# A change to a kernel

A Trainium2 kernel in Tile for eight cores. Each change is traced through the code before it is run; then its result is given, and at the end why.

## The inputs

From the reference program:

~~~python
D_MODEL = 1024
BATCH = 1
SEQ = 2048
DEPTH = 1
GRID_W = 64
CTX_LEN = 256
N_MIXERS = 3
N_ATTN_LAYERS = len(range(0, DEPTH, N_MIXERS))
N_LRU_LAYERS = len(range(1, DEPTH, N_MIXERS))
N_CONV_LAYERS = len(range(2, DEPTH, N_MIXERS))
HEAD_DIM = 64
N_HEADS = D_MODEL // HEAD_DIM
N_KV_HEADS = 4
GROUP = N_HEADS // N_KV_HEADS
WINDOW = 128
BLOCK = 128
ROPE_BASE = 10000.0
D_RNN = D_MODEL
LRU_BLOCK_W = 256
N_LRU_BLOCKS = D_RNN // LRU_BLOCK_W
LRU_CONV_W = 4
LRU_CONV_PAD = (LRU_CONV_W // 2, LRU_CONV_W - 1 - LRU_CONV_W // 2)
LRU_C = 8.0
CONV_K = 31
CONV_PAD = (CONV_K // 2, CONV_K // 2)
N_EXPERTS = 16
D_FF_EXPERT = 2 * D_MODEL
EC_CAPACITY_FACTOR = 2
DEEPNORM_ALPHA = (2 * DEPTH) ** 0.25
DEEPNORM_BETA = (8 * DEPTH) ** -0.25
LN_EPS = 1e-5
NEG_INF = -1e30
kernel_name = "hybrid_interleaved_diffusion_trunk"
~~~

The reference program's inputs, by name, type and shape, before any split over the cores:

~~~text
x: bfloat16 [1, 2048, 1024]
c: bfloat16 [1, 1024]
ctx: bfloat16 [1, 256, 1024]
c_ctx: bfloat16 [1024]
ada_w: bfloat16 [1, 1024, 6144]
ada_b: bfloat16 [1, 6144]
ln1_g: bfloat16 [1, 1024]
ln1_b: bfloat16 [1, 1024]
ln2_g: bfloat16 [1, 1024]
ln2_b: bfloat16 [1, 1024]
attn_w_qkv: bfloat16 [1, 1024, 1536]
attn_sink: bfloat16 [1, 16]
attn_w_o: bfloat16 [1, 1024, 1024]
lru_w_in: bfloat16 [0, 1024, 2048]
lru_conv_w: bfloat16 [0, 4, 1024]
lru_conv_b: bfloat16 [0, 1024]
lru_gate_a_w: bfloat16 [0, 2, 4, 256, 256]
lru_gate_a_b: bfloat16 [0, 2, 1024]
lru_gate_x_w: bfloat16 [0, 2, 4, 256, 256]
lru_gate_x_b: bfloat16 [0, 2, 1024]
lru_lambda: bfloat16 [0, 2, 1024]
lru_w_out: bfloat16 [0, 1024, 1024]
conv_w_in: bfloat16 [0, 1024, 2048]
conv_b_in: bfloat16 [0, 2048]
conv_dw_w: bfloat16 [0, 31, 1024]
conv_dw_b: bfloat16 [0, 1024]
conv_ln_g: bfloat16 [0, 1024]
conv_ln_b: bfloat16 [0, 1024]
conv_w_out: bfloat16 [0, 1024, 1024]
conv_b_out: bfloat16 [0, 1024]
moe_router: bfloat16 [1, 1024, 16]
moe_w1: bfloat16 [1, 16, 1024, 2048]
moe_w3: bfloat16 [1, 16, 1024, 2048]
moe_w2: bfloat16 [1, 16, 2048, 1024]
~~~

## The kernel

This version passes the check below. Parts that the changes do not touch are left out, as marked.

~~~python
import contextlib
import numpy as np
import concourse.bass as bass
from concourse import mybir
from concourse.replica_groups import get_cc_xor_peer_info
BF = mybir.dt.bfloat16
F32 = mybir.dt.float32
U32 = mybir.dt.uint32
I32 = mybir.dt.int32
ALU = mybir.AluOpType
ACT = mybir.ActivationFunctionType
AX = mybir.AxisListType
ET = mybir.EngineType
ALL = [list(range(8))]
MESH = ("core_a", "core_b", "hbm")
ALPHA = 2.0 ** 0.25
# ... lines 17 to 41 left out
        m[b, :, 256:384] = np.where((k >= q) & (b > 0), 0, -1e30)
        m[b, :, 512:640] = np.where((k <= q) & (b < 15), 0, -1e30)
    return _bf(m.reshape(2048, 640))
def _consts_bf():
    p = np.arange(128)
    ident = np.eye(128)
    ones = np.ones((128, 128))
    tri = (p[:, None] <= p[None, :]).astype(np.float32)
    iota = np.broadcast_to(p, (128, 128))
    blk = (p[:, None] // 64 == p[None, :] // 64).astype(np.float32)
    e6 = (p[:, None] // 3 == p[None, :] // 64).astype(np.float32)
    pcol = np.broadcast_to(p[:, None], (128, 32))
    gcol = np.broadcast_to(np.arange(16)[None, :, None], (128, 16, 2)).reshape(128, 32)
    return _bf(np.concatenate([ident, ones, tri, iota, blk, e6, pcol, gcol], axis=1))
def _consts_f32():
    p = np.arange(128)
    j = p % 64
    thr0 = np.where(j == 0, 0.0, 2.0 ** (j - 64.0))
    sel2 = np.stack([p == 0, p == 64], axis=1)
    return np.ascontiguousarray(
        np.concatenate([np.ones((128, 128)), sel2, j[:, None], thr0[:, None]], axis=1).astype(np.float32)
    )
def kernel(tc, ins, outs):
    nc = tc.nc
# ... lines 66 to 80 stand in the diff
            mybir.DependencyInfo(mybir.DependencyClass.NoSync, mybir.DependencyReason.DATA), reason="order",
        )
    with (
        tc.tile_pool(name="keep", bufs=1) as keep,
        tc.tile_pool(name="wts", bufs=6) as wpool,
        tc.tile_pool(name="dr", bufs=1, space=bass.MemoryType.DRAM) as dram,
    ):
        cb = keep.tile([128, 832], BF, name="cb")
        cf = keep.tile([128, 132], F32, name="cf")
        ident, ones, tri, iota, blk = (cb[:, i * 128:(i + 1) * 128] for i in range(5))
        e6 = cb[0:6, 640:768]
# ... lines 92 to 97 stand in the diff
        g2r = keep.tile([128, 1024], F32, name="g2r")
        l1g = keep.tile([128, 1024], BF, name="l1g")
        l1b = keep.tile([128, 1024], BF, name="l1b")
        l2g = keep.tile([128, 1024], BF, name="l2g")
        l2b = keep.tile([128, 1024], BF, name="l2b")
        x2 = keep.tile([128, 2, 1024], BF, name="x2")
        aff = keep.tile([128, 8, 2, 2], F32, name="aff")
        a48 = keep.tile([128, 2, 16, 3], BF, name="a48")
        ares = keep.tile([128, 2, 2, 16], F32, name="ares")
        hb = keep.tile([48, 2, 128], BF, name="hb")
        rt = keep.tile([128, 8, 16], BF, name="rt")
        zt = keep.tile([128, 256], BF, name="zt")
        pw = keep.tile([128, 1], F32, name="pw")
        def load_expert(e):
            lst = {}
            last = None
            for c in range(4):
                for nm in ("moe_w1", "moe_w3"):
                    t = wpool.tile([128, 8, 512], BF, name="wt", tag="wt")
                    nc.sync.dma_start(
                        out=t[:], in_=ins[nm][0, e, :, c * 512:(c + 1) * 512].rearrange("(k p) f -> p k f", p=128)
                    )
                    lst[nm, c] = t
            for c in range(4):
                t = wpool.tile([128, 4, 1024], BF, name="wt", tag="wt")
                last = nc.sync.dma_start(
                    out=t[:], in_=ins["moe_w2"][0, e, c * 512:(c + 1) * 512, :].rearrange("(k p) d -> p k d", p=128)
                )
                lst["moe_w2", c] = t
            return lst, last
        with (
            tc.tile_pool(name="att", bufs=1) as at,
            tc.tile_pool(name="attw", bufs=2) as aw,
            tc.tile_pool(name="psS", bufs=2, space=bass.MemoryType.PSUM) as psS,
            tc.tile_pool(name="psP", bufs=2, space=bass.MemoryType.PSUM) as psP,
            tc.tile_pool(name="psO", bufs=2, space=bass.MemoryType.PSUM) as psO,
            contextlib.ExitStack() as es_,
# ... lines 135 to 185 stand in the diff
            ccol = ea.tile([128, 18], F32, name="ccol")
            V.tensor_copy(ccol[:], cps[:])
            th = ea.tile([128, 16], F32, name="th")
            S.activation(th[:], ccol[:, 0:16], ACT.Tanh, scale=0.5)
            V.tensor_scalar(th[:], th[:], 0.5, 0.5, op0=ALU.mult, op1=ALU.add)
            scol = ea.tile([128, 2, 8], BF, name="scol")
            V.tensor_mul(scol[:].rearrange("p c k -> p (c k)"), th[:], ccol[:, 0:16])
            mps = psO.tile([128, 2, 2], F32, name="mps", tag="op")
            for j in range(2):
                for k in range(8):
# ... lines 196 to 219 stand in the diff
                V.tensor_tensor(ta[:], ps3, cosb, op=ALU.mult)
# ... lines 221 to 269 stand in the diff
                        op=ALU.add,
                    )
                    tq = psP.tile([128, 4, 128], BF, name="tq", tag="pt")
                    for i in range(4):
                        PE.transpose(tq[:, i, :], qr[:, i].rearrange("p s d -> p (s d)"), ident)
                    V.tensor_copy(qz[0:64, b, h * 8:h * 8 + 4, :], tq[0:64])
                    S.copy(qz[64:128, b, h * 8 + 4:h * 8 + 8, :], tq[64:128])
            rp = psO.tile([1, 512], F32, name="rp", tag="op")
            for k in range(8):
                PE.matmul(rp[:], scol[:, 0, k:k + 1], adaw2[:, k].rearrange("p j f -> p (j f)"), start=k == 0, stop=k == 7)
            mrow = ea.tile([1, 4, 128], F32, name="mrow")
            V.tensor_tensor(mrow[:], rp[:].rearrange("p (j f) -> p j f", j=4), brow[:], op=ALU.add)
            V.tensor_scalar(mrow[:, 2, :], mrow[:, 2, :], 1.0, None, op0=ALU.add)
            with tc.collective(replica_groups=ALL, shared_outs=[rows_d[:]], sems=1) as cc:
                (r,) = cc.sems
                cc.remote_dma_broadcast_einops(rows_d[:], mrow[:], remote_sem=r, repeat="R o j f -> S j (R o) f")
                cc.wait_inc(r, 16, acquire=[rows_d[:]])
            g1r = at.tile([128, 1024], F32, name="g1r")
            A2 = at.tile([128, 1024], F32, name="A2")
            B2 = at.tile([128, 1024], F32, name="B2")
            for j, t in ((0, g1r), (2, A2), (1, B2), (3, g2r)):
                nc.sync.dma_start(out=t[:], in_=rows_d[j:j + 1].rearrange("j r f -> j (r f)").to_broadcast([128, 1024]))
            es_.close()
            G.tensor_tensor(rr1[:, 0, :], l1b[:], A2[:], op=ALU.mult)
            G.tensor_tensor(B2[:], B2[:], rr1[:, 0, :], op=ALU.add)
# ... lines 295 to 358 stand in the diff
                ve = aw.tile([128, 1], F32, name="ve", tag="ve")
                V.tensor_scalar(ve[:], mv[:, 1:2], EPS, None, op0=ALU.add)
                G.tensor_tensor(rstd, ve[:], pw[:], op=ALU.pow)
                lp = psO.tile([128, 16], F32, name="lp", tag="op")
                x2T = aw.tile([128, 8, 128], BF, name="x2T", tag="x2T")
# ... lines 364 to 371 stand in the diff
                    S.copy(x2T[:, n * 4:n * 4 + 4, :], xp[:])
                    for k in range(n * 4, n * 4 + 4):
                        PE.matmul(lp[:], x2T[:, k, :], rt[:, k, :], start=k == 0, stop=k == 7)
                lm = aw.tile([128, 1], F32, name="lm", tag="lm")
                V.tensor_reduce(lm[:], lp[:], AX.X, ALU.max, negate=True)
                ls = aw.tile([128, 1], F32, name="ls", tag="ls")
                ex = aw.tile([128, 16], F32, name="ex", tag="ex")
                S.activation(ex[:], lp[:], ACT.Exp, bias=lm[:], accum_out=ls[:])
                V.reciprocal(ls[:], ls[:])
                af = aw.tile([128, 16], F32, name="af", tag="af")
                V.tensor_scalar(af[:], ex[:], ls[:], None, op0=ALU.mult)
                V.tensor_copy(a48[:, b, :, 0], af[:])
                V.tensor_tensor(ares[:, b, 0], af[:], a48[:, b, :, 0], op=ALU.subtract)
                V.tensor_copy(a48[:, b, :, 1], ares[:, b, 0])
                V.tensor_tensor(a48[:, b, :, 2], ares[:, b, 0], a48[:, b, :, 1], op=ALU.subtract)
                S.copy(aff[:, :, b, :], af[:].rearrange("p (s e) -> p s e", e=2))
                hp_ = psO.tile([48, 128], BF, name="hp_", tag="op")
                PE.transpose(hp_[:], a48[:, b].rearrange("p e c -> p (e c)"), ident)
                V.tensor_copy(hb[:, b, :], hp_[:])
        with tc.tile_pool(name="moe", bufs=1) as mo, tc.tile_pool(name="moew", bufs=2) as mw:
            vals = mo.tile([128, 16, 2], F32, name="vals")
            hv = mo.tile([6, 8, 256], BF, name="hv")
            vv = vals[:].rearrange("p (r a) e -> p r (a e)", r=8)
            with tc.collective(replica_groups=ALL, shared_outs=[vals[:], hv[:], agd[:]], sems=3) as cc:
                s0, s1, s2 = cc.sems
                cc.remote_dma_broadcast_einops(hv[:], hb[:].rearrange("q b t -> q (b t)"), remote_sem=s0, rearrange="R (S q) t -> S q R t")
                cc.remote_dma_broadcast_einops(vv, aff[:].rearrange("p s a e -> p s (a e)"), remote_sem=s1, rearrange="R p S f -> S p R f")
                cc.remote_dma_broadcast_einops(agd[:], x2[:], remote_sem=s2, repeat="R p a d -> S (R a p) d", sizes={"a": 2, "p": 128})
                cc.wait_inc(s0, 16, acquire=[hv[:]])
                cc.wait_inc(s1, 16, acquire=[vals[:]])
                cc.wait_inc(s2, 16, acquire=[agd[:]])
# ... lines 403 to 405 left out
            onesf, sel2, jcol, thr0 = cf[:, 0:128], cf[:, 128:130], cf[:, 130:131], cf[:, 131:132]
            with tc.tile_pool(name="psV", bufs=1, space=bass.MemoryType.PSUM) as psV, tc.tile_pool(
                name="psT", bufs=1, space=bass.MemoryType.PSUM
            ) as psT:
# ... lines 410 to 412 left out
                for i in range(4):
                    PE.matmul((vbd, vba)[i // 2][:, (i % 2) * 512:(i % 2) * 512 + 512], e6, hvf[:, i * 512:(i + 1) * 512], start=True, stop=True)
# ... lines 415 to 417 left out
                def count(thr):
                    cd = mw.tile([128, 1], F32, name="cd", tag="cd")
                    ca = mw.tile([128, 1], F32, name="ca", tag="ca")
                    V.tensor_scalar(jd[:], vbd[:], thr, 0.0, op0=ALU.is_ge, op1=ALU.add, accum_out=cd[:])
                    S.activation(ja[:], vba[:], ACT.Sign, bias=thr, scale=-1.0, accum_out=ca[:])
                    v = mw.tile([128, 1], F32, name="v", tag="v")
                    V.scalar_tensor_tensor(v[:], ca[:], -0.5, cd[:], op0=ALU.mult, op1=ALU.add)
                    ind = mw.tile([128, 1], BF, name="ind", tag="ind")
                    V.tensor_scalar(ind[:], v[:], CAP - 0.75 - NA / 2.0, None, op0=ALU.is_ge)
                    n = psT.tile([128, 1], F32, name="n", tag="n")
                    PE.matmul(n[:], blk, ind[:], start=True, stop=True)
                    return n
                n = count(thr0)
# ... lines 431 to 435 left out
                V.tensor_scalar(lbits[:], n[:], 62.0, 8388608.0, op0=ALU.add, op1=ALU.mult)
                lof = lbits[:].bitcast(F32)
                thr = mw.tile([128, 1], F32, name="thr", tag="thr")
                for s in range(NREF):
                    V.tensor_scalar(wk[:, s:s + 1], lof, 64.0 ** -(s + 1), None, op0=ALU.mult)
                    V.tensor_tensor(jw[:, s:s + 1], wk[:, s:s + 1], jcol, op=ALU.mult)
                    if s == 0:
                        V.scalar_tensor_tensor(lo[:], n[:], 1.5, lof, op0=ALU.is_ge, op1=ALU.mult)
                        V.tensor_tensor(thr[:], lo[:], jw[:, 0:1], op=ALU.add)
                for s in range(NREF):
                    V.tensor_tensor(lw[:], lo[:], wk[:, s:s + 1], op=ALU.subtract)
                    if s + 1 < NREF:
                        base = mw.tile([128, 1], F32, name="base", tag="base")
                        V.tensor_tensor(base[:], lw[:], jw[:, s + 1:s + 2], op=ALU.add)
                    n = count(thr[:])
                    if s + 1 < NREF:
                        thr = mw.tile([128, 1], F32, name="thr", tag="thr")
                        V.scalar_tensor_tensor(thr[:], n[:], wk[:, s:s + 1], base[:], op0=ALU.mult, op1=ALU.add)
                    V.scalar_tensor_tensor(lo[:], n[:], wk[:, s:s + 1], lw[:], op0=ALU.mult, op1=ALU.add)
                l2_ = mo.tile([128, 2], F32, name="l2_")
                V.tensor_scalar(l2_[:], sel2, lo[:], None, op0=ALU.mult)
                lp2 = psT.tile([128, 2], F32, name="lp2", tag="n")
                PE.matmul(lp2[:], onesf, l2_[:], start=True, stop=True)
                sel = mo.tile([128, 16, 2], BF, name="sel")
                V.tensor_tensor(sel[:], vals[:], lp2[:].unsqueeze(1).to_broadcast([128, 16, 2]), op=ALU.is_ge)
                pp = psT.tile([128, 2, 32], F32, name="pp", tag="pp")
                self_ = sel[:].rearrange("p g e -> p (g e)")
                PE.matmul(pp[:, 1, :], ones, self_, start=True, stop=True)
                PE.matmul(pp[:, 0, :], tri, self_, start=True, stop=True)
# ... lines 465 to 467 left out
                for e in range(2):
                    V.tensor_tensor_scan(cum[:, :, e], cf[:, 0:16], tot[:, :, e], 0.0, op0=ALU.mult, op1=ALU.add)
                V.tensor_tensor(cum[:], cum[:], tot[:], op=ALU.subtract)
                pos = mo.tile([128, 16, 2], F32, name="pos")
                posf = pos[:].rearrange("p g e -> p (g e)")
                V.tensor_tensor(posf, pp[:, 0, :], cum[:].rearrange("p g e -> p (g e)"), op=ALU.add)
                V.tensor_tensor(pos[:], pos[:], sel[:], op=ALU.mult)
# ... lines 475 to 477 left out
                V.scalar_tensor_tensor(pos[:], hm[:, :, :, 1], -128.0, pos[:], op0=ALU.mult, op1=ALU.add)
                V.tensor_scalar(posf, posf, -1.0, None, op0=ALU.add)
# ... lines 480 to 482 left out
                G.tensor_copy(info[:, :, :, 0], cb[:, 768:800].rearrange("p (g e) -> p g e", e=2))
                G.tensor_copy(info[:, :, :, 1], cb[:, 800:832].rearrange("p (g e) -> p g e", e=2))
                G.tensor_copy(info[:, :, :, 2], vals[:])
                G.tensor_tensor(res[:, 0], vals[:], info[:, :, :, 2], op=ALU.subtract)
                G.tensor_copy(info[:, :, :, 3], res[:, 0])
                G.tensor_tensor(info[:, :, :, 4], res[:, 0], info[:, :, :, 3], op=ALU.subtract)
                V.tensor_tensor(
                    inf2[:].rearrange("p g e h c -> p (g e) h c"),
                    info[:].rearrange("p g e c -> p (g e) c").unsqueeze(2).to_broadcast([128, 32, 2, 5]),
                    hm[:].rearrange("p g e h -> p (g e) h").unsqueeze(3).to_broadcast([128, 32, 2, 5]),
                    op=ALU.mult,
                )
                for e in range(2):
# ... lines 496 to 499 left out
                    for g in range(16):
                        PE.matmul(ip[:].rearrange("p h c -> p (h c)"), oh[:, g, :], inf2[:, g, e].rearrange("p h c -> p (h c)"), start=g == 0, stop=g == 15)
                    ipc = mo.tile([128, 2, 5], F32, name="ipc%d" % e)
                    V.tensor_copy(ipc[:], ip[:])
                    V.scalar_tensor_tensor(idx[:, e, :], ipc[:, :, 1], 128.0, ipc[:, :, 0], op0=ALU.mult, op1=ALU.add)
                    V.tensor_tensor(gate[:, e, :], ipc[:, :, 2], ipc[:, :, 3], op=ALU.add)
                    V.tensor_tensor(gate[:, e, :], gate[:, e, :], ipc[:, :, 4], op=ALU.add)
            with (
                contextlib.ExitStack() as es_,
                tc.tile_pool(name="psH", bufs=2, space=bass.MemoryType.PSUM) as psH,
                tc.tile_pool(name="psX", bufs=2, space=bass.MemoryType.PSUM) as psX,
                tc.tile_pool(name="psY", bufs=2, space=bass.MemoryType.PSUM) as psY,
            ):
# ... lines 513 to 515 left out
                for e in range(2):
                    xgT = mo.tile([128, 8, 256], BF, name="xgT%d" % e)
                    for hf in range(2):
                        xg = mw.tile([128, 1024], BF, name="xg", tag="xg")
                        G.indirect_dma_start(
                            out=xg[:], out_offset=None, in_=agd[:],
                            in_offset=bass.IndirectOffsetOnAxis(ap=idx[:, e, hf:hf + 1], axis=0),
                        )
                        xp = psX.tile([128, 8, 128], BF, name="xp", tag="xp")
                        for k in range(8):
                            PE.transpose(xp[:, k, :], xg[:, k * 128:(k + 1) * 128], ident)
                        V.tensor_copy(xgT[:, :, hf * 128:(hf + 1) * 128], xp[:])
                    xgTs.append(xgT)
                for e in range(2):
# ... lines 530 to 532 left out
                    for f in range(16):
                        c, fo = f // 4, (f % 4) * 128
                        hp = psH.tile([128, 2, 256], F32, name="hp", tag="hp")
                        for i, nm_ in enumerate(("moe_w1", "moe_w3")):
                            for k in range(8):
                                PE.matmul(hp[:, i, :], w[nm_, c][:, k, fo:fo + 128], xgT[:, k, :], start=k == 0, stop=k == 7)
                        sl_ = mw.tile([128, 256], F32, name="sl_", tag="sl_")
                        S.activation(sl_[:], hp[:, 0, :], ACT.Silu)
                        hm_i = V.tensor_tensor(hid[:, f, :], hp[:, 1, :], sl_[:], op=ALU.mult)
                        if e == 0 and f in (2, 3):
                            b = f - 2
                            i1 = V.tensor_scalar(rr1[:, b, :], rr1[:, b, :], mvk[:, b, 0:1], rsk[:, b:b + 1], op0=ALU.subtract, op1=ALU.mult)
                            order(i1, hm_i)
                            V.scalar_tensor_tensor(rr1[:, b, :], rr1[:, b, :], ALPHA, l1g[:], op0=ALU.mult, op1=ALU.mult)
                            V.scalar_tensor_tensor(rr1[:, b, :], l1b[:], ALPHA, rr1[:, b, :], op0=ALU.mult, op1=ALU.add)
                    if e == 1:
                        cc = es_.enter_context(tc.collective(replica_groups=ALL, shared_outs=[c_[:] for c_ in comb] + [full[0][:], full[1][:]], sems=8))
                    yt = mo.tile([128, 2, 1024], BF, name="yt%d" % e)
                    for i, (a_, b_) in enumerate(PIECES):
                        W = b_ - a_
                        for a in range(2):
                            yp = psY.tile([128, 512], F32, name="yp", tag="yp")
                            for f in range(16):
                                PE.matmul(yp[:, 0:W], hid[:, f, a * 128:(a + 1) * 128], w["moe_w2", f // 4][:, f % 4, a_:b_], start=f == 0, stop=f == 15)
                            V.scalar_tensor_tensor(yt[:, a, a_:b_], yp[:, 0:W], gate[:, e, a:a + 1], g2r[:, a_:b_], op0=ALU.mult, op1=ALU.mult)
                            kw = dict(compute_op=ALU.add) if e else {}
                            G.indirect_dma_start(
                                out=dense[i][:], out_offset=bass.IndirectOffsetOnAxis(ap=idx[:, e, a:a + 1], axis=0),
                                in_=yt[:, a, a_:b_], in_offset=None, **kw,
                            )
                        if e == 1:
                            cc.remote_dma_broadcast_einops(comb[i][:], dense[i][:], remote_sem=cc.sems[i], rearrange="R (S a p) d -> S p R a d", sizes={"a": 2, "p": 128})
                for i in range(len(PIECES)):
                    cc.wait_inc(cc.sems[i], 16, acquire=[comb[i][:]])
                rr = [rr1[:, a, :] for a in range(2)]
                st = [mo.tile([128, len(PIECES), 6], F32, name="st%d" % a) for a in range(2)]
                xo = [mo.tile([128, 1024], BF, name="xo%d" % a) for a in range(2)]
                for i, (a_, b_) in enumerate(PIECES):
                    W = b_ - a_
                    for a in range(2):
                        fp = psY.tile([128, 512], F32, name="fp", tag="yp")
                        for k in range(8):
                            PE.matmul(fp[:, 0:W], ident, comb[i][:, k, a, :], start=k == 0, stop=k == 7)
                        V.tensor_tensor(rr[a][:, a_:b_], fp[:, 0:W], rr1[:, a, a_:b_], op=ALU.add)
                        V.bn_stats(st[a][:, i, :], rr[a][:, a_:b_])
                        if i + 1 == len(PIECES):
                            mv = mo.tile([128, 2], F32, name="mv2%d" % a)
                            V.bn_aggr(mv[:], st[a][:].rearrange("p a b -> p (a b)"))
                            rstd = mo.tile([128, 1], F32, name="rstd2%d" % a)
                            V.tensor_scalar(rstd[:], mv[:, 1:2], EPS, None, op0=ALU.add)
                            G.tensor_tensor(rstd[:], rstd[:], pw[:], op=ALU.pow)
                            V.scalar_tensor_tensor(rr[a], rr[a], mv[:, 0:1], l2g[:], op0=ALU.subtract, op1=ALU.mult)
                            V.scalar_tensor_tensor(xo[a][:], rr[a], rstd[:], l2b[:], op0=ALU.mult, op1=ALU.add)
                ov = out[0].rearrange("(r a p) d -> p r a d", p=128, a=2)
                for arm in tc.SwitchCoreId([ET.Pool, ET.SP], n=128):
                    r = arm.logical % 8
                    if r == 0:
                        tot_ = sum(bin(get_cc_xor_peer_info(arm.logical + k, k).peer_dma_mask).count("1") for k in range(1, 8))
                        for a in range(2):
                            nc.sync.dma_start(out=ov[:, 0, a, :], in_=xo[a][:])
                            for q in range(2):
                                ps_ = slice(q * 64, q * 64 + 64)
                                cc.wait_inc(cc.sems[4 + a * 2 + q], tot_, acquire=[full[a][ps_]])
                                nc.sync.dma_start(out=ov[ps_, 1:8, a, :], in_=full[a][ps_, 1:8, :])
                    else:
                        p = get_cc_xor_peer_info(arm.logical, r)
                        for a in range(2):
                            for q in range(2):
                                ps_ = slice(q * 64, q * 64 + 64)
                                cc.remote_dma(
                                    full[a][ps_, r, :], xo[a][ps_, :], remote_sem=cc.sems[4 + a * 2 + q],
                                    pid=p.peer_pid, routing_id=p.peer_routing_id, dma_engine_mask=p.peer_dma_mask,
                                )
                es_.close()
~~~

## The check

Each version is built for the chip and then run in the instruction-level simulator with its race detector on. The run must end, and the outputs must be finite and agree with the reference within bounds. A version can fail by a data race, a semaphore race, a deadlock, NaN or inf, wrong values, a read of memory that it has not written, or a refusal by the build. The simulator fills memory that was never written with NaN and refuses most reads of bytes that still belong to an earlier tile. Tile gives a tile its slot at its first write; tiles of one tag take their slots in the order in which the code first writes them, while other ready work may be reordered; a deadlock over slots is found when the kernel is built.

## Change 1, to the kernel above

~~~diff
--- before.py
+++ after.py
@@ -66,15 +66,18 @@
     out = outs[0]
     V, S, G, PE = nc.vector, nc.scalar, nc.gpsimd, nc.tensor
     pid = nc.sync.partition_id()
-    off_prev = (pid * 256 + 1920) % 2048
     off_own = pid * 256
-    off_next = (pid * 256 + 256) % 2048
     d_rope = nc.inline_tensor(_rope_table(), name="c_rope")
     d_mask = nc.inline_tensor(_mask_table(), name="c_mask")
     d_cb = nc.inline_tensor(_consts_bf(), name="c_bf")
     d_cf = nc.inline_tensor(_consts_f32(), name="c_f32")
     x = ins["x"][0]
     ctx = ins["ctx"][0]
+    def after(later, earlier):
+        tc.add_manual_dep(
+            later.ins, earlier.ins.name,
+            mybir.DependencyInfo(mybir.DependencyClass.Sync, mybir.DependencyReason.DATA), reason="after",
+        )
     def order(later, earlier):
         tc.add_manual_dep(
             later.ins, earlier.ins.name,
@@ -92,6 +95,7 @@
         agd = dram.tile([2048, 1024], BF, name="agd")
         dense = [dram.tile([2048, b_ - a_], BF, name="dense%d" % i) for i, (a_, b_) in enumerate(PIECES)]
         rows_d = dram.tile([4, 8, 128], F32, name="rows_d")
+        vcd = dram.tile([256, 260], BF, name="vcd")
         rr1 = keep.tile([128, 2, 1024], F32, name="rr1")
         mvk = keep.tile([128, 2, 2], F32, name="mvk")
         rsk = keep.tile([128, 2], F32, name="rsk")
@@ -135,51 +139,29 @@
         ):
             ea = es_.enter_context(tc.tile_pool(name="early", bufs=1))
             ew = es_.enter_context(tc.tile_pool(name="earlyw", bufs=2))
-            adv = ins["ada_w"][0].rearrange("(k p) (j r f) -> p k j r f", p=128, j=6, r=8)
             crow = ea.tile([18, 128], BF, name="crow")
             nc.scalar.dma_start(out=crow[0:8, :], in_=ins["c"][0].rearrange("(k p) -> k p", p=128))
             nc.scalar.dma_start(out=crow[8:16, :], in_=ins["c_ctx"].rearrange("(k p) -> k p", p=128))
-            adab = ins["ada_b"][0].rearrange("(j r f) -> j r f", j=6, r=8)
+            nc.scalar.dma_start(out=cb[:, 0:128], in_=d_cb[:, 0:128])
             adaw1 = ea.tile([128, 8, 2, 128], BF, name="adaw1")
             for j in range(2):
                 nc.sync.dma_start(out=adaw1[:, :, j, :], in_=ins["ada_w"][0][:, bass.ds(pid * 128 + j * 1024, 128)].rearrange("(k p) f -> p k f", p=128))
-            nc.scalar.dma_start(out=cb[:], in_=d_cb[:, :])
             nc.sync.dma_start(out=crow[16:18, :], in_=ins["ada_b"][0].rearrange("(j f) -> j f", j=6)[0:2, bass.ds(pid * 128, 128)])
             xt = at.tile([128, 2, 1024], BF, name="xt")
-            xc = wpool.tile([128, 4, 1024], BF, name="wt", tag="wt")
-            xtiles = [xc[:, 0, :], xc[:, 1, :], xc[:, 2, :], xt[:, 0, :], xt[:, 1, :], xc[:, 3, :]]
+            xc = ea.tile([32, 1024], BF, name="xc")
             nc.sync.dma_start(out=xt[:], in_=x[bass.ds(off_own, 256), :].rearrange("(a p) d -> p a d", p=128))
-            nc.scalar.dma_start(out=xc[:, 0:2, :], in_=ctx.rearrange("(a p) d -> p a d", p=128))
-            nc.sync.dma_start(out=xc[:, 2, :], in_=x[bass.ds(off_prev, 128), :])
-            nc.sync.dma_start(out=xc[:, 3, :], in_=x[bass.ds(off_next, 128), :])
+            nc.sync.dma_start(out=xc[:], in_=ctx[bass.ds(pid * 32, 32), :])
             wqt = [wpool.tile([128, 8, 512], BF, name="wt", tag="wt") for _ in range(3)]
             wqs = ins["attn_w_qkv"][0].rearrange("(k p) f -> p k f", p=128)
-            nc.sync.dma_start(out=wqt[2][:], in_=wqs[:, :, 1024:1536])
-            rope = ea.tile([128, 4, 128], F32, name="rope")
-            nc.sync.dma_start(out=rope[:, 0, :], in_=d_rope[bass.ds(off_prev, 128), :])
-            nc.sync.dma_start(out=rope[:, 1:3, :], in_=d_rope[bass.ds(off_own, 256), :].rearrange("(a p) d -> p a d", p=128))
-            nc.sync.dma_start(out=rope[:, 3, :], in_=d_rope[bass.ds(off_next, 128), :])
-            for h in range(2):
-                nc.sync.dma_start(out=wqt[h][:], in_=wqs[:, :, h * 512:(h + 1) * 512])
-            mask = at.tile([128, 2, 640], BF, name="mask")
-            nc.sync.dma_start(out=mask[:], in_=d_mask[bass.ds(off_own, 256), :].rearrange("(a p) d -> p a d", p=128))
-            sinkb = at.tile([128, 16], BF, name="sinkb")
-            nc.sync.dma_start(out=sinkb[:], in_=ins["attn_sink"][0:1, :].to_broadcast([128, 16]))
-            adaw2 = wpool.tile([128, 8, 4, 128], BF, name="wt", tag="wt")
-            for j in range(4):
-                nc.sync.dma_start(out=adaw2[:, :, j, :], in_=ins["ada_w"][0][:, bass.ds(pid * 128 + (j + 2) * 1024, 128)].rearrange("(k p) f -> p k f", p=128))
-            brow = ea.tile([1, 4, 128], BF, name="brow")
-            nc.sync.dma_start(out=brow[:], in_=ins["ada_b"][0:1, :].rearrange("o (j f) -> o j f", j=6)[:, 2:6, bass.ds(pid * 128, 128)])
-            wo = at.tile([128, 8, 1024], BF, name="wo")
-            nc.sync.dma_start(out=wo[:], in_=ins["attn_w_o"][0].rearrange("(k p) f -> p k f", p=128))
-            for nm, t in (("ln1_g", l1g), ("ln1_b", l1b), ("ln2_g", l2g), ("ln2_b", l2b)):
-                nc.sync.dma_start(out=t[:], in_=ins[nm][0:1, :].to_broadcast([128, 1024]))
-            nc.sync.dma_start(out=rt[:], in_=ins["moe_router"][0].rearrange("(k p) e -> p k e", p=128))
-            nc.sync.dma_start(out=cf[:], in_=d_cf[:, :])
+            nc.scalar.dma_start(out=wqt[2][:], in_=wqs[:, :, 1024:1536])
             G.memset(zt[:], 0.0)
             G.memset(pw[:], -0.5)
             qz = at.tile([128, 2, 16, 128], BF, name="qz")
             G.memset(qz[:], 0.0)
+            vO = at.tile([128, 2, 4, 65], BF, name="vO")
+            vcx = ea.tile([32, 4, 65], BF, name="vcx")
+            G.memset(vO[:, :, :, 64:65], 1.0)
+            G.memset(vcx[:, :, 64:65], 1.0)
             modA = keep.tile([128, 8, 2, 2], F32, name="modA")
             cps = psO.tile([128, 18], BF, name="cps", tag="op")
             PE.transpose(cps[:], crow[:], ident[0:18, 0:18])
@@ -196,24 +178,37 @@
                     PE.matmul(mps[:, j, :], adaw1[:, k, j, :], scol[:, :, k], start=k == 0, stop=k == 7)
             mym = ea.tile([128, 2, 2], F32, name="mym")
             V.tensor_tensor(mym[:], mps[:], ccol[:, 16:18].unsqueeze(2).to_broadcast([128, 2, 2]), op=ALU.add)
-            V.tensor_scalar(mym[:, 1, :], mym[:, 1, :], 1.0, None, op0=ALU.add)
+            mym_i = V.tensor_scalar(mym[:, 1, :], mym[:, 1, :], 1.0, None, op0=ALU.add)
             with tc.collective(replica_groups=ALL, shared_outs=[modA[:]], sems=1) as cc:
                 (r,) = cc.sems
                 cc.remote_dma_broadcast_einops(modA[:], mym[:], remote_sem=r, repeat="R p m c -> S p R m c")
                 cc.wait_inc(r, 16, acquire=[modA[:]])
-            uT = ea.tile([128, 8, 768], BF, name="uT")
+            rope = ea.tile([128, 2, 128], F32, name="rope")
+            after(nc.sync.dma_start(out=rope[:], in_=d_rope[bass.ds(off_own, 256), :].rearrange("(a p) d -> p a d", p=128)), mym_i)
+            for h in range(2):
+                nc.sync.dma_start(out=wqt[h][:], in_=wqs[:, :, h * 512:(h + 1) * 512])
+            mask = at.tile([128, 2, 640], BF, name="mask")
+            nc.sync.dma_start(out=mask[:], in_=d_mask[bass.ds(off_own, 256), :].rearrange("(a p) d -> p a d", p=128))
+            sinkb = at.tile([128, 16], BF, name="sinkb")
+            nc.sync.dma_start(out=sinkb[:], in_=ins["attn_sink"][0:1, :].to_broadcast([128, 16]))
+            uT = ea.tile([128, 8, 288], BF, name="uT")
             for k in range(8):
-                tp = psP.tile([128, 768], BF, name="tp", tag="pt")
-                for t in (3, 4, 0, 1, 2, 5):
-                    PE.transpose(tp[:, t * 128:(t + 1) * 128], xtiles[t][:, k * 128:(k + 1) * 128], ident)
+                tp = psP.tile([128, 288], BF, name="tp", tag="pt")
+                for t in range(2):
+                    PE.transpose(tp[:, t * 128:(t + 1) * 128], xt[:, t, k * 128:(k + 1) * 128], ident)
+                PE.transpose(tp[:, 256:288], xc[:, k * 128:(k + 1) * 128], ident[0:32, 0:32])
                 if k % 2 == 0:
-                    S.activation(uT[:, k, 256:768], tp[:, 256:768], ACT.Identity, bias=modA[:, k, 0, 0:1], scale=modA[:, k, 1, 0:1])
-                    S.activation(uT[:, k, 0:256], tp[:, 0:256], ACT.Identity, bias=modA[:, k, 0, 1:2], scale=modA[:, k, 1, 1:2])
+                    S.activation(uT[:, k, 0:256], tp[:, 0:256], ACT.Identity, bias=modA[:, k, 0, 0:1], scale=modA[:, k, 1, 0:1])
+                    S.activation(uT[:, k, 256:288], tp[:, 256:288], ACT.Identity, bias=modA[:, k, 0, 1:2], scale=modA[:, k, 1, 1:2])
                 else:
-                    V.tensor_scalar(uT[:, k, 256:768], tp[:, 256:768], modA[:, k, 1, 0:1], modA[:, k, 0, 0:1], op0=ALU.mult, op1=ALU.add)
-                    V.tensor_scalar(uT[:, k, 0:256], tp[:, 0:256], modA[:, k, 1, 1:2], modA[:, k, 0, 1:2], op0=ALU.mult, op1=ALU.add)
-            vt = at.tile([128, 6, 256], BF, name="vt")
-            kT = at.tile([128, 2, 768], BF, name="kT")
+                    V.tensor_scalar(uT[:, k, 0:256], tp[:, 0:256], modA[:, k, 1, 0:1], modA[:, k, 0, 0:1], op0=ALU.mult, op1=ALU.add)
+                    V.tensor_scalar(uT[:, k, 256:288], tp[:, 256:288], modA[:, k, 1, 1:2], modA[:, k, 0, 1:2], op0=ALU.mult, op1=ALU.add)
+            kO = at.tile([128, 2, 2, 128], BF, name="kO")
+            kH = at.tile([128, 2, 2, 128], BF, name="kH")
+            vH = at.tile([128, 2, 4, 65], BF, name="vH")
+            kC = at.tile([128, 8, 2, 32], BF, name="kC")
+            vC = at.tile([128, 2, 260], BF, name="vC")
+            kcx = ea.tile([128, 2, 32], BF, name="kcx")
             def rope_mul(ps3, cosb, s1, s2, nsh):
                 ta = ew.tile([128, *nsh, 64], F32, name="ropa", tag="ropa")
                 tb = ew.tile([128, *nsh, 64], F32, name="ropb", tag="ropb")
@@ -221,49 +216,77 @@
                 V.tensor_tensor(tb[..., 0:32], ps3[..., 32:64], s1, op=ALU.mult)
                 V.tensor_tensor(tb[..., 32:64], ps3[..., 0:32], s2, op=ALU.mult)
                 return ta, tb
-            for tp_ in range(3):
-                kv = psS.tile([128, 2, 512], F32, name="kv", tag="sp")
-                for i in range(2):
-                    t = tp_ * 2 + i
-                    for k in range(8):
-                        PE.matmul(kv[:, i, :], uT[:, k, t * 128:(t + 1) * 128], wqt[2][:, k, :], start=k == 0, stop=k == 7)
-                S.copy(vt[:, tp_ * 2:tp_ * 2 + 2, :], kv[:, :, 256:512])
-                kr = ew.tile([128, 2, 4, 64], BF, name="kr", tag="kr")
-                if tp_ == 0:
-                    S.copy(kr[:].rearrange("p i g d -> p i (g d)"), kv[:, :, 0:256])
-                else:
-                    rt0 = tp_ * 2 - 2
-                    for i in range(2):
-                        k3 = kv[:, i, 0:256].rearrange("p (g d) -> p g d", g=4)
-                        ta, tb = rope_mul(
-                            k3,
-                            rope[:, rt0 + i, 0:64].unsqueeze(1).to_broadcast([128, 4, 64]),
-                            rope[:, rt0 + i, 64:96].unsqueeze(1).to_broadcast([128, 4, 32]),
-                            rope[:, rt0 + i, 96:128].unsqueeze(1).to_broadcast([128, 4, 32]),
-                            (4,),
-                        )
-                        G.tensor_tensor(kr[:, i], ta[:], tb[:], op=ALU.add)
-                kp = psP.tile([128, 2, 2, 128], BF, name="kp", tag="pt")
-                for i in range(2):
-                    for gp in range(2):
-                        PE.transpose(kp[:, gp, i, :], kr[:, i, 2 * gp:2 * gp + 2, :].rearrange("p g d -> p (g d)"), ident)
-                V.tensor_copy(kT[:, :, tp_ * 256:tp_ * 256 + 256], kp[:].rearrange("p g i t -> p g (i t)"))
+            kv = psS.tile([128, 2, 512], F32, name="kv", tag="sp")
+            kr = ea.tile([128, 2, 4, 64], BF, name="kr")
+            for i in range(2):
+                for k in range(8):
+                    PE.matmul(kv[:, i, :], uT[:, k, i * 128:(i + 1) * 128], wqt[2][:, k, :], start=k == 0, stop=k == 7)
+                S.copy(vO[:, i, :, 0:64], kv[:, i, 256:512].rearrange("p (g d) -> p g d", g=4))
+                ta, tb = rope_mul(
+                    kv[:, i, 0:256].rearrange("p (g d) -> p g d", g=4),
+                    rope[:, i, 0:64].unsqueeze(1).to_broadcast([128, 4, 64]),
+                    rope[:, i, 64:96].unsqueeze(1).to_broadcast([128, 4, 32]),
+                    rope[:, i, 96:128].unsqueeze(1).to_broadcast([128, 4, 32]),
+                    (4,),
+                )
+                V.tensor_tensor(kr[:, i], ta[:], tb[:], op=ALU.add)
+            kcp = psO.tile([128, 2, 32], F32, name="kcp", tag="op")
+            for gp in range(2):
+                for k in range(8):
+                    PE.matmul(kcp[:, gp, :], wqt[2][:, k, gp * 128:(gp + 1) * 128], uT[:, k, 256:288], start=k == 0, stop=k == 7)
+            S.copy(kcx[:], kcp[:])
+            vcp = psO.tile([32, 256], F32, name="vcp", tag="op")
+            for k in range(8):
+                PE.matmul(vcp[:], uT[:, k, 256:288], wqt[2][:, k, 256:512], start=k == 0, stop=k == 7)
+            S.copy(vcx[:, :, 0:64], vcp[:].rearrange("p (g d) -> p g d", g=4))
+            kp = psP.tile([128, 2, 2, 128], BF, name="kp", tag="pt")
+            for i in range(2):
+                for gp in range(2):
+                    PE.transpose(kp[:, i, gp, :], kr[:, i, 2 * gp:2 * gp + 2, :].rearrange("p g d -> p (g d)"), ident)
+            V.tensor_copy(kO[:], kp[:])
+            with tc.collective(replica_groups=ALL, shared_outs=[kC[:], kH[:], vH[:], vcd[:]], sems=3) as cc:
+                s0, s1, s2 = cc.sems
+                cc.remote_dma_broadcast_einops(vcd[:], vcx[:].rearrange("p g d -> p (g d)"), remote_sem=s0, repeat="R p f -> S (R p) f")
+                cc.remote_dma_broadcast_einops(kC[:], kcx[:], remote_sem=s1, repeat="R p g t -> S p R g t")
+                for arm in tc.SwitchCoreId([ET.Pool], n=128):
+                    r = arm.logical % 8
+                    got = 0
+                    for nb, slot, sl in (((r + 7) % 8, 1, 0), ((r + 1) % 8, 0, 1)):
+                        p = get_cc_xor_peer_info(arm.logical, r ^ nb)
+                        for dst, src in ((kH[:, slot].rearrange("p g t -> p (g t)"), kO[:, sl].rearrange("p g t -> p (g t)")), (vH[:, slot].rearrange("p g d -> p (g d)"), vO[:, sl].rearrange("p g d -> p (g d)"))):
+                            cc.remote_dma(dst, src, remote_sem=s2, pid=p.peer_pid, routing_id=p.peer_routing_id, dma_engine_mask=p.peer_dma_mask)
+                            got += bin(get_cc_xor_peer_info(arm.logical - r + nb, r ^ nb).peer_dma_mask).count("1")
+                    cc.wait_inc(s2, got, acquire=[kH[:], vH[:]])
+                cc.wait_inc(s0, 16, acquire=[vcd[:]])
+                cc.wait_inc(s1, 16, acquire=[kC[:]])
+            nc.sync.dma_start(out=vC[:], in_=vcd[:].rearrange("(a p) f -> p a f", p=128))
+            adaw2 = wpool.tile([128, 8, 4, 128], BF, name="wt", tag="wt")
+            for j in range(4):
+                dm = nc.sync.dma_start(out=adaw2[:, :, j, :], in_=ins["ada_w"][0][:, bass.ds(pid * 128 + (j + 2) * 1024, 128)].rearrange("(k p) f -> p k f", p=128))
+            brow = ea.tile([1, 4, 128], BF, name="brow")
+            nc.sync.dma_start(out=brow[:], in_=ins["ada_b"][0:1, :].rearrange("o (j f) -> o j f", j=6)[:, 2:6, bass.ds(pid * 128, 128)])
+            wo = at.tile([128, 8, 1024], BF, name="wo")
+            nc.sync.dma_start(out=wo[:], in_=ins["attn_w_o"][0].rearrange("(k p) f -> p k f", p=128))
+            for nm, t in (("ln1_g", l1g), ("ln1_b", l1b)):
+                nc.sync.dma_start(out=t[:], in_=ins[nm][0:1, :].to_broadcast([128, 1024]))
+            nc.sync.dma_start(out=rt[:], in_=ins["moe_router"][0].rearrange("(k p) e -> p k e", p=128))
+            nc.sync.dma_start(out=cb[:, 128:832], in_=d_cb[:, 128:832])
+            nc.sync.dma_start(out=cf[:], in_=d_cf[:, :])
             for b in range(2):
                 qp = psS.tile([128, 1024], F32, name="qp", tag="sp")
                 for h in range(2):
                     for k in range(8):
-                        PE.matmul(qp[:, h * 512:(h + 1) * 512], uT[:, k, 384 + b * 128:512 + b * 128], wqt[h][:, k, :], start=k == 0, stop=k == 7)
+                        PE.matmul(qp[:, h * 512:(h + 1) * 512], uT[:, k, b * 128:b * 128 + 128], wqt[h][:, k, :], start=k == 0, stop=k == 7)
                     q3 = qp[:, h * 512:(h + 1) * 512].rearrange("p (g d) -> p g d", g=8)
                     ta, tb = rope_mul(
                         q3,
-                        rope[:, 1 + b, 0:64].unsqueeze(1).to_broadcast([128, 8, 64]),
-                        rope[:, 1 + b, 64:96].unsqueeze(1).to_broadcast([128, 8, 32]),
-                        rope[:, 1 + b, 96:128].unsqueeze(1).to_broadcast([128, 8, 32]),
+                        rope[:, b, 0:64].unsqueeze(1).to_broadcast([128, 8, 64]),
+                        rope[:, b, 64:96].unsqueeze(1).to_broadcast([128, 8, 32]),
+                        rope[:, b, 96:128].unsqueeze(1).to_broadcast([128, 8, 32]),
                         (8,),
                     )
                     qr = ew.tile([128, 4, 2, 64], BF, name="qr", tag="qr")
-                    eng = V if h == 0 else G
-                    eng.tensor_tensor(
+                    (V if b == 0 else G).tensor_tensor(
                         qr[:].rearrange("p i s d -> p s i d"),
                         ta[:].rearrange("p (s i) d -> p s i d", s=2),
                         tb[:].rearrange("p (s i) d -> p s i d", s=2),
@@ -295,64 +318,79 @@
             G.tensor_tensor(A2[:], l1g[:], A2[:], op=ALU.mult)
             nsink = at.tile([128, 16], F32, name="nsink")
             G.tensor_scalar(nsink[:], sinkb[:], -1.0, None, op0=ALU.mult)
+            for nm, t in (("ln2_g", l2g), ("ln2_b", l2b)):
+                nc.sync.dma_start(out=t[:], in_=ins[nm][0:1, :].to_broadcast([128, 1024]))
             wA, last_dma = load_expert(0)
             for i, (a_, b_) in enumerate(PIECES):
                 dv = dense[i][:].rearrange("(n p) w -> p n w", p=128)
                 for n in range(0, 16, 4):
                     nc.sync.dma_start(out=dv[:, n:n + 4, :], in_=zt[:, 0:b_ - a_].unsqueeze(1).to_broadcast([128, 4, b_ - a_]))
             for b in range(2):
+                E = G if b == 0 else V
                 nm = aw.tile([128, 16], F32, name="nm", tag="nm")
-                rs = aw.tile([128, 16], F32, name="rs", tag="rs")
                 ob = aw.tile([128, 16, 64], BF, name="ob", tag="ob")
                 oT = aw.tile([128, 8, 128], BF, name="oT", tag="oT")
-                for hg in range(2):
-                    op = psO.tile([128, 8, 64], F32, name="op", tag="op")
-                    for hh in range(8):
-                        h = hg * 8 + hh
-                        g = h // 4
+                for g in range(4):
+                    op = psO.tile([128, 4, 65], F32, name="op", tag="op")
+                    for hh in range(4):
+                        h = g * 4 + hh
+                        gp = g // 2
                         sp = psS.tile([128, 1024], F32, name="sp", tag="sp")
                         lq = qz[:, b, h, :]
-                        PE.matmul(sp[:, 256:512], lq, kT[:, g // 2, 0:256], start=True, stop=True)
-                        PE.matmul(sp[:, 512:896], lq, kT[:, g // 2, 256 + b * 128:640 + b * 128], start=True, stop=True)
+                        PE.matmul(sp[:, 256:512].rearrange("p (r t) -> p r t", r=8), lq, kC[:, :, gp, :], start=True, stop=True)
+                        PE.matmul(sp[:, 640 - b * 128:896 - b * 128].rearrange("p (i t) -> p i t", i=2), lq, kO[:, :, gp, :], start=True, stop=True)
+                        PE.matmul(sp[:, 512 + b * 256:640 + b * 256], lq, kH[:, b, gp, :], start=True, stop=True)
                         sm = aw.tile([128, 640], F32, name="sm", tag="sm")
                         V.tensor_tensor_reduce(
                             out=sm[:], in0=sp[:, 256:896], in1=mask[:, b, :], scale=-0.125, scalar=nsink[:, h:h + 1],
                             op0=ALU.add, op1=ALU.min, accum_out=nm[:, h:h + 1],
                         )
                         p = aw.tile([128, 640], BF, name="p", tag="p")
-                        S.activation(p[:], sm[:], ACT.Exp, bias=nm[:, h:h + 1], scale=-1.0, accum_out=rs[:, h:h + 1])
+                        S.activation(p[:], sm[:], ACT.Exp, bias=nm[:, h:h + 1], scale=-1.0)
                         pt = psP.tile([128, 5, 128], BF, name="pt", tag="pt")
                         for j in range(5):
                             PE.transpose(pt[:, j, :], p[:, j * 128:(j + 1) * 128], ident)
                         pT = aw.tile([128, 5, 128], BF, name="pT", tag="pT")
-                        if h % 2 == 0:
+                        if h % 4 == 0:
                             V.tensor_copy(pT[:], pt[:])
                         else:
                             S.copy(pT[:], pt[:])
+                        win = [vH[:, 0, g], vO[:, 0, g], vO[:, 1, g], vH[:, 1, g]][b:b + 3]
+                        vals_ = [vC[:, 0, g * 65:g * 65 + 65], vC[:, 1, g * 65:g * 65 + 65]] + win
                         for j in range(5):
-                            vi = j if j < 2 else j + b
-                            PE.matmul(op[:, hh, :], pT[:, j, :], vt[:, vi, g * 64:(g + 1) * 64], start=j == 0, stop=j == 4)
-                    hs = slice(hg * 8, hg * 8 + 8)
-                    es = aw.tile([128, 8], F32, name="es", tag="es")
+                            PE.matmul(op[:, hh, :], pT[:, j, :], vals_[j], start=j == 0, stop=j == 4)
+                    if g == 3 and b == 1:
+                        ypb = psS.tile([128, 1024], F32, name="ypb", tag="sp")
+                        for n in range(2):
+                            for k in range(6):
+                                PE.matmul(ypb[:, n * 512:(n + 1) * 512], oT[:, k, :], wo[:, k, n * 512:(n + 1) * 512], start=k == 0, stop=False)
+                    hs = slice(g * 4, g * 4 + 4)
+                    es = aw.tile([128, 4], F32, name="es", tag="es")
                     V.tensor_tensor(es[:], nm[:, hs], nsink[:, hs], op=ALU.subtract)
                     S.activation(es[:], es[:], ACT.Exp)
-                    V.tensor_tensor(es[:], es[:], rs[:, hs], op=ALU.add)
+                    V.tensor_tensor(es[:], es[:], op[:, :, 64], op=ALU.add)
                     V.reciprocal(es[:], es[:])
-                    V.tensor_tensor(ob[:, hs, :], op[:], es[:].unsqueeze(2).to_broadcast([128, 8, 64]), op=ALU.mult)
-                    tq = psP.tile([128, 4, 128], BF, name="tq", tag="pt")
-                    for j in range(4):
-                        PE.transpose(tq[:, j, :], ob[:, hg * 8 + 2 * j:hg * 8 + 2 * j + 2, :].rearrange("p a d -> p (a d)"), ident)
-                    S.copy(oT[:, hg * 4:hg * 4 + 4, :], tq[:])
+                    V.tensor_tensor(ob[:, hs, :], op[:, :, 0:64], es[:].unsqueeze(2).to_broadcast([128, 4, 64]), op=ALU.mult)
+                    tq = psP.tile([128, 2, 128], BF, name="tq", tag="pt")
+                    for j in range(2):
+                        PE.transpose(tq[:, j, :], ob[:, g * 4 + 2 * j:g * 4 + 2 * j + 2, :].rearrange("p a d -> p (a d)"), ident)
+                    S.copy(oT[:, g * 2:g * 2 + 2, :], tq[:])
                 st = aw.tile([128, 2, 6], F32, name="st", tag="st")
                 rb = rr1[:, b, :]
                 for n in range(2):
                     sl = slice(n * 512, (n + 1) * 512)
-                    yp = psO.tile([128, 512], F32, name="yp", tag="op")
-                    for k in range(8):
-                        PE.matmul(yp[:], oT[:, k, :], wo[:, k, sl], start=k == 0, stop=k == 7)
+                    if b == 0:
+                        yp = psO.tile([128, 512], F32, name="yp", tag="op")
+                        for k in range(8):
+                            PE.matmul(yp[:], oT[:, k, :], wo[:, k, sl], start=k == 0, stop=k == 7)
+                        ypn = yp[:]
+                    else:
+                        for k in range(6, 8):
+                            PE.matmul(ypb[:, sl], oT[:, k, :], wo[:, k, sl], start=False, stop=k == 7)
+                        ypn = ypb[:, sl]
                     t = aw.tile([128, 512], F32, name="t", tag="t")
-                    V.tensor_tensor(t[:], yp[:], g1r[:, sl], op=ALU.mult)
-                    V.scalar_tensor_tensor(rb[:, sl], xt[:, b, sl], ALPHA, t[:], op0=ALU.mult, op1=ALU.add)
+                    V.tensor_tensor(t[:], ypn, g1r[:, sl], op=ALU.mult)
+                    E.scalar_tensor_tensor(rb[:, sl], xt[:, b, sl], ALPHA, t[:], op0=ALU.mult, op1=ALU.add)
                     V.bn_stats(st[:, n, :], rb[:, sl])
                 mv, rstd = mvk[:, b, :], rsk[:, b:b + 1]
                 V.bn_aggr(mv, st[:].rearrange("p a b -> p (a b)"))
@@ -364,8 +402,8 @@
                 for n in range(2):
                     sl = slice(n * 512, (n + 1) * 512)
                     t2 = aw.tile([128, 512], F32, name="t2", tag="t")
-                    V.scalar_tensor_tensor(t2[:], rb[:, sl], mv[:, 0:1], A2[:, sl], op0=ALU.subtract, op1=ALU.mult)
-                    V.scalar_tensor_tensor(x2[:, b, sl], t2[:], rstd, B2[:, sl], op0=ALU.mult, op1=ALU.add)
+                    E.scalar_tensor_tensor(t2[:], rb[:, sl], mv[:, 0:1], A2[:, sl], op0=ALU.subtract, op1=ALU.mult)
+                    E.scalar_tensor_tensor(x2[:, b, sl], t2[:], rstd, B2[:, sl], op0=ALU.mult, op1=ALU.add)
                     xp = psP.tile([128, 4, 128], BF, name="xp", tag="pt")
                     for k in range(4):
                         PE.transpose(xp[:, k, :], x2[:, b, n * 512 + k * 128:n * 512 + (k + 1) * 128], ident)
~~~

### Trace

**Step 1. Hunks in order.**
- Head: `off_prev` and `off_next` go; a helper `after` adds a Sync edge.
- DRAM: new `vcd` [256, 260] BF.
- Loads: `cb` comes in two parts (0:128 early, 128:832 late). `xc` becomes [32, 1024] in `ea`. Halo rows are no longer loaded, and `wqt[2]` goes on the scalar queue. `vO` and `vcx` get a column of ones.
- Projection: `uT` shrinks to 288 columns. K and V are computed for the core's own 256 rows and 32 context rows.
- A new collective with 3 semaphores fills `kC`, `kH`, `vH` and `vcd`.
- Late loads follow it.
- Attention: one `op` [128, 4, 65] per KV group, the row sum taken from column 64, a partial `ypb` under tag `sp`, and `E` = G or V.
- LN1 second part: `E` again.

**Step 2. Does anything read removed names or unloaded constants?** `xtiles`, `vt`, `kT`, `rs`, `adv` and `adab` have no printed reader left. Of `cb`, only `ident` is used before the late load: `cps`, `tp`, `kp`, `tq`. It is written by `nc.scalar.dma_start(out=cb[:, 0:128], ...)`. `ones`, `tri`, `blk` and `e6` first appear in the MoE part, after `cb[:, 128:832]`. `cf` is likewise loaded before it. The left-out lines 403 to 417 lie later still.

**Step 3. `wt` slots (6).** First writes run `wqt[2]`, `wqt[0]`, `wqt[1]`, `adaw2`, then twelve expert tiles. The first two expert tiles take the free slots; the third needs `wqt[2]` back, and its readers (`kv`, `kcp`, `vcp`) need nothing later on the SP queue. The next three need `wqt[0]`, `wqt[1]` and `adaw2`, read by `qp` and `rp`, whose inputs were queued earlier. Expert tile seven waits for the MoE. The `ln2` loads stand before `load_expert`, so attention and LN need no DMA from behind that stall. The `dense` zeroing behind it is first needed by the scatter, after `hid` has used w1 and w3. Chunk 0 is released by f = 0..3, so the queue moves. No cycle.

**Step 4. The `after` edge.** The rope DMA on SP waits for `mym_i` on V. `mym` needs `adaw1`, `crow` and `cb[:, 0:128]`, all queued before rope. The edge points backward only.

**Step 5. Projection shapes.** `tp` is [128, 288] BF, 576 bytes, one bank. `xc` is transposed with `ident[0:32, 0:32]` into 256:288. Own columns take modulation index 0 and context columns index 1, as before. `kv[:, 0, :]` and `kv[:, 1, :]` are separate 2 KiB banks, so S and V reading the first while PE writes the second do not collide. `kcp` is `wqt[2]` columns gp*128.. transposed against `uT`: [128, 32], heads 2gp and 2gp+1 on partitions, the same layout as the transposed `kr`. Context keys get no rope, as before. `kr` is now added on V from SBUF `ta` and `tb`.

**Step 6. Are all bytes sent in the collective written?** `vO` columns 0:64 come from S.copy for i = 0, 1, column 64 from G.memset; `vcx` has the same two writers on 32 partitions. `kO` is copied whole from `kp`; `kcx` whole from `kcp`. `vcd` receives rows R*32+p, 8×32 = 256, then `vC` reads it as (a p), matching context row order. `kC[:, R, gp, t]` flattened as (r t) is also token R*32+t. Keys and values agree.

**Step 7. Halo direction.** Core r = 0: nb = 7, slot 1, sl 0, so its block 0 lands in core 7's `kH[:, 1]`; nb = 1, slot 0, sl 1, so block 1 lands in core 1's `kH[:, 0]`. Core 3: block 0 to core 2 slot 1, block 1 to core 4 slot 0. Core 7: block 0 to core 6, block 1 to core 0 slot 0. Slot 0 is thus the previous block and slot 1 the next. The wrapped blocks at cores 0 and 7 are masked by `(b > 0)` and `(b < 15)`.

**Step 8. Can the wait on `s2` pass early or never?** Each core receives two DMAs from each of two neighbours. `got` adds the popcount of the sender's mask toward this core, once per dst, so four additions. For core 0: core 7 with xor 7 twice, core 1 with xor 1 twice. `tot_` in the passing code counts the same way, one popcount per incoming DMA. One wait takes the full sum, so no partial count is accepted. `s0` and `s1` each have one broadcast and a wait of 16. The waits acquire `kH`, `vH`, `vcd` and `kC` before attention. The arms name Pool alone, and hold no SP instruction.

**Step 9. Score tile.** For b = 0: context 256:512 (bank 0), own 640:896, previous halo 512:640 (bank 1). For b = 1: own 512:768, next halo 768:896. Every column 256:896 is written and each matmul stays in one bank. `win` gives vH0, vO0, vO1 for b = 0 and vO0, vO1, vH1 for b = 1, in the same order.

**Step 10. `op` accumulation.** Four groups of 65 columns, 1040 bytes in one bank. Each hh runs j = 0..4 to completion before the next start. The Trainium skill's PSUM page says a starting matmul clears the bits of the whole bank but not the data; finished groups therefore keep their sums. `op[:, :, 64]` is the sum of p, replacing `rs`. `es` takes one PSUM input.

**Step 11. Does `ypb` break its own open groups?** n = 0 and n = 1 occupy different banks, each started once at k = 0. k = 0..5 read `oT` written at g = 0, 1, 2; k = 6, 7 follow the g = 3 copy, with start False. No `sp` tile is requested after `ypb`, so none waits for its slot. PE on bank 1 while V reads bank 0 is legal.

**Step 12. `E` = G for b = 0.** Operands `xt`, `t`, `rb`, `A2`, `B2`, `x2`, `mv` and `rstd` are all SBUF; `yp` is read by V. GpSimd cannot touch PSUM, and here it does not. The printed passing code has no `G.scalar_tensor_tensor`, and the Trainium skill does not say whether that form is accepted there; a small doubt remains for the build.

**Step 13. Space.** PSUM: psS 4, psP 2 and psO 2 banks, total 8. SBUF shrinks through `uT`, `kT`, `vt` and `rope` by more than the new tiles add.

**Step 14. Weighing.** No fault was met. The riskiest new access is the PE read of `kH` and `vH` filled by neighbours, closed by `cc.wait_inc(s2, got, acquire=[kH[:], vH[:]])`. The residual doubts are that wait inside the switch and the Pool operation. The forecast is that the version passes.

Verdict before the run: it passes the check (chance of passing: 82 in 100).

### Result

The version was refused by the build.

~~~text
ValueError: I-1557: Engine Pool is invalid for TensorScalarPtr instruction. Must be DVE. A scalar_tensor_tensor runs only on the Vector engine (DVE), and the compiler refuses the program. Use nc.vector.scalar_tensor_tensor
~~~

## Trying a fix

Step 12 left this form in doubt. The message's "Engine Pool" is `E = G if b == 0 else V` at b = 0; its TensorScalarPtr is `E.scalar_tensor_tensor`, written for `rb`, `t2` and `x2`. Written as `scalar_tensor_tensor`, all three must go to V, since any left on Pool in this form repeats I-1557.

~~~diff
--- before.py
+++ after.py
@@ -327,5 +327,4 @@
                     nc.sync.dma_start(out=dv[:, n:n + 4, :], in_=zt[:, 0:b_ - a_].unsqueeze(1).to_broadcast([128, 4, b_ - a_]))
             for b in range(2):
-                E = G if b == 0 else V
                 nm = aw.tile([128, 16], F32, name="nm", tag="nm")
                 ob = aw.tile([128, 16, 64], BF, name="ob", tag="ob")
@@ -391,5 +390,5 @@
                     t = aw.tile([128, 512], F32, name="t", tag="t")
                     V.tensor_tensor(t[:], ypn, g1r[:, sl], op=ALU.mult)
-                    E.scalar_tensor_tensor(rb[:, sl], xt[:, b, sl], ALPHA, t[:], op0=ALU.mult, op1=ALU.add)
+                    V.scalar_tensor_tensor(rb[:, sl], xt[:, b, sl], ALPHA, t[:], op0=ALU.mult, op1=ALU.add)
                     V.bn_stats(st[:, n, :], rb[:, sl])
                 mv, rstd = mvk[:, b, :], rsk[:, b:b + 1]
@@ -403,6 +402,6 @@
                     sl = slice(n * 512, (n + 1) * 512)
                     t2 = aw.tile([128, 512], F32, name="t2", tag="t")
-                    E.scalar_tensor_tensor(t2[:], rb[:, sl], mv[:, 0:1], A2[:, sl], op0=ALU.subtract, op1=ALU.mult)
-                    E.scalar_tensor_tensor(x2[:, b, sl], t2[:], rstd, B2[:, sl], op0=ALU.mult, op1=ALU.add)
+                    V.scalar_tensor_tensor(t2[:], rb[:, sl], mv[:, 0:1], A2[:, sl], op0=ALU.subtract, op1=ALU.mult)
+                    V.scalar_tensor_tensor(x2[:, b, sl], t2[:], rstd, B2[:, sl], op0=ALU.mult, op1=ALU.add)
                     xp = psP.tile([128, 4, 128], BF, name="xp", tag="pt")
                     for k in range(4):
~~~

The three instructions return to the engine that ran them in the passing kernel, with unchanged operands, so I-1557 cannot recur from them. The remaining G calls are `tensor_tensor`, `tensor_scalar` with an immediate, copies and memsets, all forms that passed before. No tile or semaphore count changes. The refusal may have hidden a second fault in the new collective with its `s2` wait in the switch, or in the slots; the counts and banks recounted hold, so a pass is likely. Chance of passing: 83 in 100.

The patched version passed the check.

The run confirms that Pool's `scalar_tensor_tensor` was the fault and that no second one stops the check; the patched version was not run on a chip. The patch cures the fault and gives up the change's move of this b = 0 arithmetic to Pool. The forecast's "The remaining G calls are" list omits `G.indirect_dma_start`, which also stood in the passing kernel. No other printed place needs mending.

## Why change 1 failed

The rule that decides the case comes from the build's message: a `scalar_tensor_tensor` is accepted on the Vector engine alone, wherever its operands lie. Before the change the three statements were written on V outright, which kept them legal for both values of b.

On a chip. The build refuses this version, so no program exists and nothing reaches a chip.

The trace in hindsight. Step 12 stood at the right lines and went wrong in its weighing. It tested memory ("GpSimd cannot touch PSUM, and here it does not") and noted that "The printed passing code has no `G.scalar_tensor_tensor`". It then left the engine's acceptance of the instruction as "a small doubt". Step 14 opened with "No fault was met" and forecast a pass although nothing had shown that Pool accepts the instruction.

The printed evidence leaned the other way. Every `scalar_tensor_tensor` in the printed lines of the passing kernel is on V, while G in those lines carries only `tensor_tensor`, `tensor_scalar`, `tensor_copy`, memset and indirect DMA. That pattern suggests the rule without proving it.

Step 14's other doubt, the wait inside the switch, was no fault here: `got` is the full sum that step 8 counts, and arms may announce their own totals. The patched version keeps that wait and passed. The slot, halo, score-column and bank numbers of steps 3, 7, 9 and 10 recount correctly. Step 2 has a harmless slip: it lists `tq` among the uses of `ident` before the late load of `cb`, but the `tq` transposes stand after that load and read only columns 0:128.

To carry over. When a change sends an instruction to another engine through a variable such as `E`, check that this engine accepts that very instruction, not only its operands' memory. `scalar_tensor_tensor` is accepted on the Vector engine alone.
